# A change to a kernel

A Trainium2 kernel in raw Bass. Each change is traced through the code before it is run; then its result is given, and at the end why.

## The inputs

From the reference program:

~~~python
D_MODEL = 1024
BATCH = 1
SEQ = 256
DEPTH = 2
GRID_W = 64
NA_HEADS = 8
NA_HEAD_DIM = 64
NA_WIDTH = NA_HEADS * NA_HEAD_DIM
NA_KH_MAX = 8
NA_KW = 16
FN_GROUPS = 8
FN_GROUP_DIM = 64
FN_WIDTH = FN_GROUPS * FN_GROUP_DIM
LRU_BLOCKS = 8
LRU_BLOCK_DIM = 64
LRU_WIDTH = LRU_BLOCKS * LRU_BLOCK_DIM
LRU_C = 8.0
CONV_W = 4
CONV_PAD_LEFT = 2
N_BRANCH = 3
BRANCH_WIDTH = 512
SPLITS = [NA_WIDTH, 2 * NA_WIDTH, 3 * NA_WIDTH, 3 * NA_WIDTH + FN_WIDTH,
          3 * NA_WIDTH + FN_WIDTH + LRU_WIDTH, 3 * NA_WIDTH + FN_WIDTH + 2 * LRU_WIDTH]
IN_COLS = 3 * NA_WIDTH + FN_WIDTH + 2 * LRU_WIDTH + N_BRANCH * D_MODEL
D_FF = 3 * D_MODEL
N_EXPERTS = 8
TOP_K = 2
D_FF_EXPERT = D_FF // TOP_K
N_DENSE = (DEPTH + 1) // 2
N_MOE = DEPTH // 2
RMS_EPS = 1e-6
kernel_name = 'hybrid_na_fnet_rglru_moe_encoder'
_drawn_inputs = setup_inputs
def setup_inputs(seed: int = 0) -> dict:
    key = jax.random.key(seed)
    ks = jax.random.split(key, 24)
    f32 = jnp.float32
    def nrm(kk, shape, scale):
        return jax.random.normal(kk, shape, f32) * scale
    a_c = jax.random.uniform(ks[11], (DEPTH, 2, LRU_WIDTH), f32, 0.9, 0.999)
    a_base = a_c ** (1.0 / LRU_C)
    lru_lambda = jnp.log(a_base) - jnp.log1p(-a_base)
    return {
        'x': nrm(ks[0], (BATCH, SEQ, D_MODEL), 1.0),
        'norm_mix_g': 1.0 + nrm(ks[1], (DEPTH, D_MODEL), 0.02),
        'w_in': nrm(ks[2], (DEPTH, D_MODEL, IN_COLS), D_MODEL ** -0.5),
        'b_in': nrm(ks[3], (DEPTH, IN_COLS), 0.02),
        'na_rpb': nrm(ks[4], (DEPTH, NA_HEADS, 2 * NA_KH_MAX - 1, 2 * NA_KW - 1), 0.02),
        'conv_w': nrm(ks[5], (DEPTH, CONV_W, LRU_WIDTH), CONV_W ** -0.5),
        'conv_b': nrm(ks[6], (DEPTH, LRU_WIDTH), 0.02),
        'lru_wa': nrm(ks[7], (DEPTH, 2, LRU_BLOCKS, LRU_BLOCK_DIM, LRU_BLOCK_DIM), LRU_BLOCK_DIM ** -0.5),
        'lru_ba': nrm(ks[8], (DEPTH, 2, LRU_WIDTH), 0.02),
        'lru_wx': nrm(ks[9], (DEPTH, 2, LRU_BLOCKS, LRU_BLOCK_DIM, LRU_BLOCK_DIM), LRU_BLOCK_DIM ** -0.5),
        'lru_bx': nrm(ks[10], (DEPTH, 2, LRU_WIDTH), 0.02),
        'lru_lambda': lru_lambda,
        'w_branch': nrm(ks[12], (DEPTH, N_BRANCH, BRANCH_WIDTH, D_MODEL), BRANCH_WIDTH ** -0.5),
        'w_out': nrm(ks[13], (DEPTH, D_MODEL, D_MODEL), D_MODEL ** -0.5),
        'norm_ffn_g': 1.0 + nrm(ks[14], (DEPTH, D_MODEL), 0.02),
        'ffn_w_gu': nrm(ks[15], (N_DENSE, D_MODEL, 2 * D_FF), D_MODEL ** -0.5),
        'ffn_w_down': nrm(ks[16], (N_DENSE, D_FF, D_MODEL), D_FF ** -0.5),
        'router_w': nrm(ks[17], (N_MOE, D_MODEL, N_EXPERTS), D_MODEL ** -0.5),
        'moe_w_gu': nrm(ks[18], (N_MOE, N_EXPERTS, D_MODEL, 2 * D_FF_EXPERT), D_MODEL ** -0.5),
        'moe_w_down': nrm(ks[19], (N_MOE, N_EXPERTS, D_FF_EXPERT, D_MODEL), D_FF_EXPERT ** -0.5),
        'final_g': 1.0 + nrm(ks[20], (D_MODEL,), 0.02),
    }
def setup_inputs(seed=0):
    import zlib
    import numpy as np
    out = dict(_drawn_inputs(seed))
    spreads = {}
    factors = {'na_rpb': 14.599, 'lru_ba': 26.001, 'lru_bx': 7.631, 'final_g': 8.692}
    for name, (base, spread) in spreads.items():
        noise = np.random.default_rng([zlib.crc32(name.encode()), seed]).standard_normal(out[name].shape)
        drawn = base * np.exp(spread * noise) if base else spread * noise
        out[name] = __import__('jax').numpy.asarray(drawn.astype(out[name].dtype))
    for name, factor in factors.items():
        out[name] = (out[name] * factor).astype(out[name].dtype)
    return out
~~~

## The kernel

This version passes the check below. Parts that the changes do not touch are left out, as marked.

~~~python
import math
from contextlib import ExitStack
import numpy as np
import concourse.bass as bass
from concourse import mybir
F32 = mybir.dt.float32
F32R = mybir.dt.float32r
U32 = mybir.dt.uint32
I32 = mybir.dt.int32
ALU = mybir.AluOpType
ACT = mybir.ActivationFunctionType
AX_X = mybir.AxisListType.X
GELU_C = math.sqrt(2 / math.pi)
P = 128
SEQ, D = 256, 1024
TT = SEQ // P
# ... lines 17 to 19 left out
HEADS, HD = 8, 64
KH_MAX, KW = 8, 16
BR = 512
BC = BR // P
# ... lines 24 to 26 left out
SCALE = HD ** -0.5
# ... lines 28 to 34 left out
RH_MOE = 6
AHEAD = RH - 1
AHEAD_MOE = RH_MOE - 1
# ... lines 38 to 44 left out
U_MIX = U_IN + U_BR + U_OUT
FF_STEPS = D_FF // 512
U_FF = 12 * FF_STEPS
# ... lines 48 to 51 left out
BASE_MOE = 2 * U_MIX + U_FF
AT_F1, AT_F2, AT_LF, AT_LB, AT_GELU, AT_ATT = 8, 12, 16, 25, 34, 28
AT_CONV = 9
UNITS_ATT = [(hp, t) for hp in range(HEADS // 2) for t in range(TT)]
# ... lines 56 to 81 left out
        at = C_DFT + t * SEQ
# ... lines 83 to 90 left out
def build(nc, x, norm_mix_g, w_in, b_in, rpb, conv_w, conv_b, lru_wa, lru_ba, lru_wx, lru_bx,
          lru_lambda, w_branch, w_out, norm_ffn_g, ffn_w_gu, ffn_w_down, router_w, moe_w_gu,
          moe_w_down, final_g, consts, out):
    with ExitStack() as ctx:
        def sb(name, shape, dt=F32):
            return ctx.enter_context(nc.sbuf_tensor(name, shape, dt))
        def sem(name):
            return ctx.enter_context(nc.semaphore(name))
# ... lines 99 to 104 left out
        yh = sb("yh", [P, 3 * BC, SEQ], F32R)
        yl = sb("yl", [P, 3 * BC, SEQ], F32R)
        gates = sb("gates", [P, 3 * KC, SEQ])
        gflat = gates[:, :, :].rearrange("p c s -> p (c s)")
        hn = gflat[:, 0:TT * D].rearrange("p (t d) -> p t d", t=TT)
# ... lines 110 to 154 left out
        last_first = p_t[:, 0, :, :].rearrange("p a s -> p (a s)")
        g_rows = p_t[0:KC, 0, 0, 0:P]
        g_col = col[:, 184:184 + KC]
        ps = ctx.enter_context(nc.psum_tensor("ps", [P, 8, 512], F32))
# ... lines 159 to 170 left out
        O_SP, O_NSP, O_HBA, O_HBX, O_BQ, O_GB = 0, 16, 32, 48, 64, 72
        lam_w = small[:, 96:192].rearrange("p (a b) -> p a b", a=6)
        ss, rms, rinv = small[:, 0:2], small[:, 2:4], small[:, 4:6]
# ... lines 174 to 196 left out
        raw_full = [sem(f"raw_full{i}") for i in range(RAW)]
        mix_full = [sem(f"mix_full{i}") for i in range(RAW_MOE - RAW)]
        hi_done, lo_done, unit_used = sem("hi_done"), sem("lo_done"), sem("unit_used")
        g_in, g_turned, g_ok0 = sem("g_in"), sem("g_turned"), sem("g_ok0")
        first_h, first_l = sem("first_h"), sem("first_l")
        ident_in, const_in, vec_in, rw_in = sem("ident_in"), sem("const_in"), sem("vec_in"), sem("rw_in")
        x_in = [sem(f"x_in{t}") for t in range(TT)]
        bias_in = [sem(f"bias_in{hp}") for hp in range(HEADS // 2)]
        wlru_in, row_in = sem("wlru_in"), sem("row_in")
        vec_t, col_ok, lam_act, col2_ok, zeroed = sem("vec_t"), sem("col_ok"), sem("lam_act"), sem("col2_ok"), sem("zeroed")
        eps_ok, bias_ok = sem("eps_ok"), sem("bias_ok")
        h_ready, squares, rms_ok, normed = sem("h_ready"), sem("squares"), sem("rms_ok"), sem("normed")
        xt_ps, xh_ok, xl_ok, acc_first = sem("xt_ps"), sem("xh_ok"), sem("xl_ok"), sem("acc_first")
        evac_a, evac_d = sem("evac_a"), sem("evac_d")
        f1_ps, ut_a, ut_d, f2_ps, yb_full, yb_h, yb_l = sem("f1_ps"), sem("ut_a"), sem("ut_d"), sem("f2_ps"), sem("yb_full"), sem("yb_h"), sem("yb_l")
        conv_ok, lru_ps, lru_tanh, lru_dec, mult_in, mult_ok, scanned = (
            sem("conv_ok"), sem("lru_ps"), sem("lru_tanh"), sem("lru_dec"), sem("mult_in"), sem("mult_ok"), sem("scanned"))
        gelu_in, gelu_t, yc_ok, yc_h, yc_l = sem("gelu_in"), sem("gelu_t"), sem("yc_ok"), sem("yc_h"), sem("yc_l")
        s_ps, s_max, p_exp, p_norm, pt_ps, pt_ok, av_ps, ya_h, ya_l = (
            sem("s_ps"), sem("s_max"), sem("p_exp"), sem("p_norm"), sem("pt_ps"), sem("pt_ok"), sem("av_ps"), sem("ya_h"), sem("ya_l"))
        merged, mh_ok, ml_ok = sem("merged"), sem("mh_ok"), sem("ml_ok")
        ft_ps = sem("ft_ps")
        gate_low, gate_sum, up_low, up_sum = sem("gate_low"), sem("gate_sum"), sem("up_low"), sem("up_sum")
        silu_ok, prod_ok, ah_ok, al_ok, at_ps = sem("silu_ok"), sem("prod_ok"), sem("ah_ok"), sem("al_ok"), sem("at_ps")
        xt_a, xt_d, lg_ps, g_first, lg_d, w2_ok, mask_ok, comb_ok, pos_ps, cnt_ps, cnt_ok = (
            sem("xt_a"), sem("xt_d"), sem("lg_ps"), sem("g_first"), sem("lg_d"), sem("w2_ok"), sem("mask_ok"), sem("comb_ok"), sem("pos_ps"),
            sem("cnt_ps"), sem("cnt_ok"))
        gw_ok = sem("gw_ok")
        g_route_in, rw_ok, half_acc, h_half = sem("g_route_in"), sem("rw_ok"), sem("half_acc"), sem("h_half")
        y_ok, y_out, y_at_ok, y_added = sem("y_ok"), sem("y_out"), sem("y_at_ok"), sem("y_added")
        y_in = [sem("y_in0"), sem("y_in1")]
        zero_ok = sem("zero_ok")
        rows_out, token_ok, row_ps, row_ok, xr_in = sem("rows_out"), sem("token_ok"), sem("row_ps"), sem("row_ok"), sem("xr_in")
        g_ok, gth_ps, xgh_ok, xgl_ok, gt_ps, gt_ok, slot_zero, ysh_ok, ysl_ok, sc_ps, sc_add = (
            sem("g_ok"), sem("gth_ps"), sem("xgh_ok"), sem("xgl_ok"), sem("gt_ps"), sem("gt_ok"), sem("slot_zero"),
# ... lines 232 to 238 stand in the diff
        def group_end(l, n):
            return BASE_MIX[l] + (4 * (n + 1) if n < len(GROUPS) else U_IN + 2 * (n + 1 - len(GROUPS)))
# ... lines 241 to 246 left out
        def place(u):
            if u < BASE_MOE:
                return raw[:, u % RAW, :], raw_full[u % RAW], 16 * (u // RAW + 1)
            turn, j = (u - BASE_MOE) // RAW_MOE, (u - BASE_MOE) % RAW_MOE
            if j < RAW:
                return raw[:, (BASE_MOE + j) % RAW, :], raw_full[(BASE_MOE + j) % RAW], 16 * ((BASE_MOE + j) // RAW + turn + 1)
            return mix[:, UNIT * (j - RAW):UNIT * (j - RAW + 1)], mix_full[j - RAW], 16 * (turn + 1)
        def halves(u):
            if u in (BASE_FF, BASE_MIX[1]):
                return yhf[:, 0:UNIT], ylf[:, 0:UNIT]
            if u in (BASE_FF + 1, BASE_MIX[1] + 1):
                return yhf[:, 2 * UNIT:3 * UNIT], ylf[:, 2 * UNIT:3 * UNIT]
            if u < BASE_MOE:
                j = (u - 2 if BASE_FF <= u < BASE_MIX[1] else u) % RH
                return w_hi[:, j, :], w_lo[:, j, :]
            j = (u - BASE_MOE) % RH_MOE
            if j < RH:
                return w_hi[:, j, :], w_lo[:, j, :]
            at = UNIT * (j - RH)
            return yhf[:, at:at + UNIT], ylf[:, at:at + UNIT]
# ... lines 267 to 280 left out
        def _(sp):
            def load(base, k, src, i=0, per=0):
# ... lines 283 to 285 left out
                if u >= ring:
                    sp.wait_ge(lo_done, i * per + (u - ring + 1))
                sp.dma_start(dst.rearrange("p (k n) -> p k n", k=src.shape[1]), src).then_inc(arrived, 16)
# ... lines 289 to 292 left out
            def load_tables(l, k):
                if 0 <= k < 4:
                    g, hh = k // 2, k % 2
                    w = (lru_wa, lru_wx)[g]
                    for d in range(2):
                        sp.dma_start(wlru[hh * HD:(hh + 1) * HD, d, g, :, :],
                                     w[l, d, hh::2, :, :].rearrange("m c o -> c m o")).then_inc(wlru_in, 16)
# ... lines 300 to 306 left out
            def load_vectors():
                sp.dma_start(rows_in[0:2 * NB, 0, :], b_in.rearrange("l (j p) -> (l j) p", p=P)).then_inc(vec_in, 16)
                r = 0
                for src, n in ((conv_w.rearrange("l t (m p) -> (l t m) p", p=P), O_CB - O_CW),
# ... lines 311 to 314 left out
                    sp.dma_start(rows_in[r:r + n, 1, :], src).then_inc(vec_in, 16)
                    r += n
                sp.dma_start(cst[:, P:], consts[:, P:]).then_inc(const_in, 16)
                sp.dma_start(rw[:, :, :], router_w[0].rearrange("(c p) e -> p c e", p=P)).then_inc(rw_in, 16)
            def mixer(l):
                if l:
                    sp.wait_ge(s_max, NA * l)
                    sp.wait_ge(lru_ps, 2 * l)
                k = 0
                for g in GROUPS:
                    for r in range(4):
                        load(BASE_MIX[l], k, square(w_in[l], r, g))
                        if l == 0 and k == 0:
                            sp.dma_start(h[:, 1, :], x[0, P:2 * P, :]).then_inc(x_in[1], 16)
# ... lines 329 to 356 left out
            def experts(p):
                base = BASE_MOE + p * E * U_EX
                if p == 0:
                    sp.wait_ge(lo_done, BASE_MOE)
                with sp.Fori(0, E) as e:
# ... lines 362 to 373 left out
            sp.dma_start(h[:, 0, :], x[0, 0:P, :]).then_inc(x_in[0], 16)
# ... lines 375 to 378 left out
            sp.wait_ge(cnt_ok, 1)
            most = sp.value_load(cnt_i[0:1, 0:1], min_val=0, max_val=SEQ)
# ... lines 381 to 387 stand in the diff
        def _(pool):
            def load_row(src, offset, read=None, count=0):
# ... lines 390 to 395 stand in the diff
                n = 2 * BT_SLOTS
                m = cst[:, C_MASK:C_MASK + GRID_W].unsqueeze(1).to_broadcast([P, n, GRID_W])
                pool.tensor_tensor(bias_t[:, n * hp:n * hp + n, :], bias_t[:, n * hp:n * hp + n, :], m,
                                   ALU.add).then_inc(bias_ok, 1)
            def mixer(l):
                load_row(b_in, l * IN_COLS + 2 * BR, normed, 2 * TT * (2 * l + 1))
                for hp in range(HEADS // 2):
                    mask_tables(l, hp)
                load_row(norm_ffn_g, l * D, evac_d, evacs(DVE_EVACS, l, GROUPS.index(V)))
# ... lines 405 to 410 left out
            load_row(norm_mix_g, D, normed, 2 * TT * 2)
            pool.dma_start(g_route[:, :], norm_ffn_g[1].rearrange("(c p) -> p c", p=P),
                           allow_slow_non_contiguous=True).then_inc(g_route_in, 16)
            pool.wait_ge(rw_in, 16)
            pool.wait_ge(g_route_in, 16)
# ... lines 416 to 425 stand in the diff
                pool.wait_ge(gth_ps, 2 * e + 2)
                pool.indirect_dma_start(xrow, None, hn_rows, bass.IndirectOffsetOnAxis(slot_row[:, 0:1], 0)).then_inc(xr_in, 16)
# ... lines 428 to 439 left out
        def _(act):
# ... lines 441 to 445 left out
            def hi(base, k, i=0, per=0):
# ... lines 447 to 452 left out
                act.activation(halves(u)[0], src, ACT.Copy).then_inc(hi_done, 1)
# ... lines 454 to 458 left out
            def last_norm(t):
# ... lines 460 to 465 left out
                act.activation(rms[:, t:t + 1], ss[:, t:t + 1], ACT.Sqrt, scale=1.0 / D,
                               bias=rms_bias[:, t:t + 1]).then_inc(rms_ok, 1)
            def norm(n, t):
                if n == 0:
                    act.wait_ge(x_in[t], 16)
                else:
                    act.wait_ge(h_half if n == 3 else h_ready, 2 * t + 2 if n == 3 else TT * (n - 1) + t + 1)
                act.activation(junk[:, t, :], h[:, t, :], ACT.Square, accum_out=ss[:, t:t + 1]).then_inc(squares, 1)
                act.wait_ge(squares, TT * n + t + 1)
                act.activation(rms[:, t:t + 1], ss[:, t:t + 1], ACT.Sqrt, scale=1.0 / D,
                               bias=eps_t[:, 0:1]).then_inc(rms_ok, 1)
# ... lines 477 to 479 left out
            def first_hi(t, pairs):
                act.wait_ge(g_ok0, 1)
                for r in pairs:
                    act.wait_ge(xt_ps, 2 * t + r // 2 + 1)
                    for c in (2 * r, 2 * r + 1):
                        ins = act.activation(xh[:, c, P * t:P * t + P], first_turned(t, c), ACT.Copy,
                                             scale=g_col[:, c:c + 1])
                    ins.then_inc(first_h, 1)
            def norm_hi(n, t, b):
                act.wait_ge(xt_ps, 4 * n + 2 * t + b + 1)
                act.activation(xh[:, 4 * b:4 * b + 4, P * t:P * t + P],
                               ps[:, 4 + 2 * t + b, :].rearrange("p (c s) -> p c s", c=4), ACT.Copy).then_inc(xh_ok, 1)
# ... lines 492 to 503 left out
            def mixer(l):
# ... lines 505 to 520 left out
                for k in range(U_MIX):
# ... lines 522 to 529 left out
                    if k <= U_IN and k % 4 == 0 and n >= 0 and ACT_EVACS[n]:
# ... lines 531 to 534 left out
                        if g == Q:
                            for m in range(2):
                                i = act.activation(q_t[:, m, :], ps[:, b0, SEQ * m:SEQ * m + SEQ], ACT.Identity,
                                                   scale=SCALE, bias=col2[:, O_BQ + 4 * l + m:O_BQ + 4 * l + m + 1])
# ... lines 539 to 556 left out
                    if k == AT_F2 + 1:
                        act.wait_ge(yb_full, l + 1)
                        act.activation(yhf[:, D:2 * D], lru[:, 2, :], ACT.Copy).then_inc(yb_h, 1)
# ... lines 560 to 592 left out
                    if k == AT_GELU + 2:
                        act.wait_ge(gelu_in, l + 1)
                        act.activation(lru[:, 0, :], lru[:, 0, :], ACT.Tanh, scale=GELU_C).then_inc(gelu_t, 1)
                    if k == AT_GELU + 5:
                        act.wait_ge(yc_ok, l + 1)
                        act.activation(yhf[:, 2 * D:3 * D], lru[:, 1, :], ACT.Copy, scale=0.5).then_inc(yc_h, 1)
                    j = (k - AT_ATT) // 2 if (k - AT_ATT) % 2 == 0 else -1
                    if 2 <= j < NA + 2:
# ... lines 601 to 603 left out
                        act.activation(pt_t[:, :, :].rearrange("p h s -> p (h s)"), ps[:, 7, :],
                                       ACT.Copy).then_inc(pt_ok, 1)
                    if 0 <= j < NA:
                        act.wait_ge(s_max, NA * l + j + 1)
                        for hh in range(2):
                            ins = act.activation(p_t[:, j % 2, hh, :], p_t[:, j % 2, hh, :], ACT.Exp,
                                                 bias=nmax[:, j % 2, hh:hh + 1], accum_out=rsum[:, j % 2, hh:hh + 1])
                        ins.then_inc(p_exp, 1)
# ... lines 612 to 618 stand in the diff
                                act.wait_ge(merged, 4 * l + 2 * dg + b + 1)
                                at = 1024 * dg + 512 * b
                                act.activation(xhf[:, at:at + 512], gflat[:, at:at + 512],
                                               ACT.Copy, scale=0.5).then_inc(mh_ok, 1)
                    if RH <= k + AHEAD < U_MIX:
                        hi(B, k + AHEAD)
            def step_hi(n, dst, i=0, per=0):
                for b in range(2):
                    act.wait_ge(prod_ok, 2 * i * per + (2 * n - 1 + b))
                    act.activation(dst[:, 512 * b:512 * b + 512], prod_t[:, 512 * b:512 * b + 512],
                                   ACT.Copy).then_inc(ah_ok, 1)
            def turned_hi():
                for t in range(TT):
                    act.wait_ge(ft_ps, t + 1)
                    act.activation(yh[:, 0:4, P * t:P * t + P], ps[:, 4 + t, :].rearrange("p (c s) -> p c s", c=4),
                                   ACT.Copy).then_inc(ah_ok, 1)
            def dense():
# ... lines 636 to 641 left out
                def gate_copy(n, half, end, i=0):
                    act.wait_ge(unit_used, i * 12 + end)
                    act.wait_ge(silu_ok, 2 * i + (2 * (n - 1) + half))
                    act.activation(gate_sb, ps[:, 0:2, SEQ:2 * SEQ], ACT.Copy).then_inc(gate_low, 1)
# ... lines 646 to 650 left out
                def up_copy(n, half, end, i=0):
                    act.wait_ge(unit_used, i * 12 + end)
                    act.wait_ge(prod_ok, 2 * i + (2 * (n - 1) + half))
                    act.activation(up_sb, ps[:, 2:4, SEQ:2 * SEQ], ACT.Copy).then_inc(up_low, 1)
# ... lines 655 to 680 left out
            def experts(p):
# ... lines 682 to 686 left out
                def weighted_g(e):
# ... lines 688 to 692 left out
                    for t in range(TT):
                        ins = act.activation(gw_t[:, t, :], g_t[:, 2 * t, :].bitcast(F32), ACT.Copy,
                                             scale=comb[:, t, bass.ds(e, 1)])
                    ins.then_inc(gw_ok, 1)
                def gather_hi(n, e):
                    for b in range(2):
                        act.wait_ge(gth_ps, e * 2 + (2 * n + b + 1))
                        act.activation(xg_h[:, 512 * b:512 * b + 512], ps[:, 6 + b, :], ACT.Copy).then_inc(xgh_ok, 1)
# ... lines 701 to 705 left out
                def rows_hi(n, e, last=False):
                    if not last:
                        act.wait_ge(unit_used, e * U_EX + B)
                    for b in range(2):
# ... lines 710 to 713 left out
                        ins = act.activation(ys_h[:, 512 * b:512 * b + 512], ps[:, 4 + b, :], ACT.Copy,
                                             scale=slot_w)
                        ins.then_inc(ysh_ok, 1)
                def product_hi(e, s):
                    act.wait_ge(at_ps, e * FE_STEPS + at_count(p, s))
                    o = 2048 + 512 * (s % 2)
                    act.activation(yhf[:, o:o + 512], ps[:, 2 * (s % 2), :], ACT.Copy).then_inc(ah_ok, 1)
                def rows_turned(t):
                    act.wait_ge(xt_ps, 4 * 3 + 2 * t + 1)
                    act.activation(xt_3d[:, 0:4, P * t:P * t + P], ps[:, 4, :].rearrange("p (c s) -> p c s", c=4),
                                   ACT.Copy).then_inc(xt_a, 1)
# ... lines 725 to 747 left out
                def turn(e, last):
                    if p:
                        rows_hi(2, e)
                    for k in range(AHEAD_MOE, U_EX + AHEAD_MOE):
# ... lines 752 to 764 left out
                        if k == 21 + AHEAD_MOE and (p or last):
                            act.wait_ge(gt_ps, e + 2 if p else 1)
                            act.activation(gt_t[:, :], ps[:, 6, 0:P], ACT.Copy).then_inc(gt_ok, 1)
                            act.activation(weighted, ps[:, 6, P:2 * P], ACT.Copy, accum_out=slot_w).then_inc(gt_ok, 1)
# ... lines 769 to 794 left out
            mixer(1)
            experts(0)
            with act.If(most[0] > FIRST_SLOTS):
# ... lines 798 to 805 stand in the diff
            links = [0]
            most = []
            def link(ins):
# ... lines 809 to 811 left out
            def lo(base, k, i=0, per=0):
                u = base + k
                dve.wait_ge(hi_done, i * per + (u + 1))
                w_h, w_l = halves(u)
                dve.tensor_tensor(w_l, place(u)[0], w_h.bitcast(F32), ALU.subtract).then_inc(lo_done, 1)
            def weigh(n, halves=range(2)):
                dve.wait_ge(row_in, 16 * {1: 2, 2: 3, 3: 5, 4: 6}[n])
                if n < 4:
                    dve.wait_ge(h_ready, TT * (n - 1) + 1)
# ... lines 821 to 827 stand in the diff
                for half in range(2):
                    q = slice(512 * half, 512 * half + 512)
                    if n == 0:
                        dve.tensor_scalar(hn[:, t, q], h[:, t, q], rinv[:, t:t + 1], None, ALU.mult).then_inc(normed, 1)
                        continue
                    if t == 0:
                        if n < 4:
                            dve.wait_ge(weighed, 2 * (n - 1) + half + 1)
                        src = last_first if n == 4 and half == 0 else hn[:, 0, q]
                        dve.tensor_scalar(hn[:, 0, q], src, rinv[:, 0:1], None, ALU.mult).then_inc(out_ok if n == 4 else normed, 1)
                        continue
                    dve.scalar_tensor_tensor(out=hn[:, t, q], in0=h[:, t, q], scalar=rinv[:, t:t + 1],
                                             in1=row[:, q], op0=ALU.mult, op1=ALU.mult).then_inc(out_ok if n == 4 else normed, 1)
# ... lines 841 to 844 left out
            def first_lo(t, pairs):
                for r in pairs:
                    dve.wait_ge(first_h, 4 * t + r + 1)
                    for c in (2 * r, 2 * r + 1):
                        at = (slice(None), c, slice(P * t, P * t + P))
# ... lines 850 to 852 left out
            def norm_lo(n, t, b):
                dve.wait_ge(xh_ok, 4 * (n - 1) + 2 * t + b + 1)
                at = (slice(None), slice(4 * b, 4 * b + 4), slice(P * t, P * t + P))
                dve.tensor_tensor(xl[at], ps[:, 4 + 2 * t + b, :].rearrange("p (c s) -> p c s", c=4),
                                  xh[at].bitcast(F32), ALU.subtract).then_inc(xl_ok, 1)
# ... lines 858 to 908 left out
            def mixer(l):
# ... lines 910 to 924 left out
                for k in range(U_MIX):
# ... lines 926 to 995 left out
                    if k == AT_F2 + 2:
                        dve.wait_ge(yb_h, l + 1)
                        dve.tensor_tensor(ylf[:, D:2 * D], lru[:, 2, :], yhf[:, D:2 * D].bitcast(F32),
                                          ALU.subtract).then_inc(yb_l, 1)
                    j = (k - AT_ATT) // 2 if (k - AT_ATT) % 2 == 0 else -1
                    if 0 <= j < NA:
                        hp, t = UNITS_ATT[j]
                        dve.wait_ge(s_ps, NA * l + j + 1)
                        dve.wait_ge(bias_ok, 4 * l + hp + 1)
# ... lines 1005 to 1007 left out
                        bias = bias_t[:, 2 * hp * BT_SLOTS:2 * (hp + 1) * BT_SLOTS, :]\
# ... lines 1009 to 1014 left out
                    if 1 <= j < NA + 1:
                        b2 = (j - 1) % 2
                        dve.wait_ge(p_exp, NA * l + j)
                        link(dve.reciprocal(rrec[:, b2, :], rsum[:, b2, :]))
                        for hh in range(2):
                            i = dve.tensor_scalar(p_t[:, b2, hh, :], p_t[:, b2, hh, :], rrec[:, b2, hh:hh + 1], None,
                                                  ALU.mult)
                        i.then_inc(p_norm, 1)
# ... lines 1023 to 1030 stand in the diff
                            t_3d = t_buf.rearrange("p (m s) -> p m s", m=BC)
                            a_3d = lru[:, 0, :].rearrange("p (m s) -> p m s", m=BC)
                            dve.wait_ge(lru_dec, 2 * (2 * l + d) + 2)
# ... lines 1034 to 1071 left out
                    if k == AT_GELU + 7:
                        dve.wait_ge(yc_h, l + 1)
                        dve.scalar_tensor_tensor(out=ylf[:, 2 * D:3 * D], in0=lru[:, 1, :], scalar=0.5,
                                                 in1=yhf[:, 2 * D:3 * D].bitcast(F32), op0=ALU.mult,
                                                 op1=ALU.subtract).then_inc(yc_l, 1)
# ... lines 1077 to 1099 left out
                    for dg in range(2):
                        if k == U_IN + 6 * (dg + 1) + 1:
                            for b in range(2):
                                dve.wait_ge(mh_ok, 4 * l + 2 * dg + b + 1)
                                at = 1024 * dg + 512 * b
                                dve.scalar_tensor_tensor(out=xlf[:, at:at + 512], in0=gflat[:, at:at + 512], scalar=0.5,
                                                         in1=xhf[:, at:at + 512].bitcast(F32), op0=ALU.mult,
                                                         op1=ALU.subtract).then_inc(ml_ok, 1)
# ... lines 1108 to 1173 left out
            def experts(p):
                B = BASE_MOE + p * E * U_EX
                def product_rows(s, e):
                    dve.wait_ge(unit_used, e * U_EX + (B + (8, 16, 28)[s]))
                    dve.wait_ge(silu_ok, e * FE_STEPS + ff_count(p, 0, s))
                    dve.wait_ge(prod_ok, e * FE_STEPS + (ff_count(p, 0, s) - 1))
                    if s or p:
                        dve.wait_ge(at_ps, e * FE_STEPS + (at_count(p, s) - 1))
                    dve.tensor_tensor(prod_t[:, 0:512], ps[:, 2 * (s % 2) + 1, :], silu_t[:, 0:512],
                                      ALU.mult).then_inc(prod_ok, 1)
                def product_lo(s, e):
                    dve.wait_ge(ah_ok, e * FE_STEPS + ff_count(p, 0, s))
                    o = 2048 + 512 * (s % 2)
                    dve.tensor_tensor(ylf[:, o:o + 512], ps[:, 2 * (s % 2), :], yhf[:, o:o + 512].bitcast(F32),
                                      ALU.subtract).then_inc(al_ok, 1)
# ... lines 1189 to 1191 left out
                def gather_lo(n, e):
                    for b in range(2):
                        dve.wait_ge(xgh_ok, e * 2 + (2 * n + b + 1))
                        dve.tensor_tensor(xg_l[:, 512 * b:512 * b + 512], ps[:, 6 + b, :],
                                          xg_h[:, 512 * b:512 * b + 512].bitcast(F32), ALU.subtract).then_inc(xgl_ok, 1)
                def rows_lo(n, e, bs=range(2)):
                    for b in bs:
                        dve.wait_ge(ysh_ok, e * 2 + (2 * (n - 1) + b + 1))
                        dve.scalar_tensor_tensor(out=ys_l[:, 512 * b:512 * b + 512], in0=ps[:, 4 + b, :], scalar=slot_w,
                                                 in1=ys_h[:, 512 * b:512 * b + 512].bitcast(F32), op0=ALU.mult,
                                                 op1=ALU.subtract).then_inc(ysl_ok, 1)
# ... lines 1203 to 1208 left out
                if p == 0:
# ... lines 1210 to 1227 left out
                    top_two(1)
                    link(dve.tensor_tensor(wtop[:, :, 1:2], top8[:, :, 1:2], top8[:, :, 0:1], ALU.subtract))
# ... lines 1230 to 1236 stand in the diff
                dve.memset(slot_w, 0.0).then_inc(slot_zero if p else y_ok, 1 if p else 2)
                if p:
                    for k in range(AHEAD_MOE):
# ... lines 1240 to 1247 stand in the diff
                def turn(e, last):
                    if p:
                        rows_lo(2, e)
                    elif last:
# ... lines 1252 to 1259 stand in the diff
                            lo(B, k, e, U_EX)
                        if last and p == 0 and k == 5:
                            most.append(dve.value_load(cnt_i[0:1, 0:1], min_val=0, max_val=SEQ))
                        if k == 6 + AHEAD_MOE and not last:
# ... lines 1264 to 1271 stand in the diff
                            combine(COMBINE.index(k - AHEAD_MOE))
                        if k == 12 + AHEAD_MOE:
# ... lines 1274 to 1281 stand in the diff
                            gather_lo(E * p + 1, e)
                with dve.Fori(0, E - 1) as e:
                    turn(e, False)
# ... lines 1285 to 1292 left out
                rows_lo(tail, 0, range(1, 2))
                dve.wait_ge(sc_add, 4 * tail - 3)
                weigh(4, range(1))
# ... lines 1296 to 1301 stand in the diff
                limit = cst[:, C_LIMIT:C_LIMIT + E * TT].rearrange("p (t e) -> p t e", t=TT)
                base = cst[:, C_BASE:C_BASE + E * TT].rearrange("p (t e) -> p t e", t=TT)
                link(dve.tensor_tensor(at, pos[:, :, 0:E], base, ALU.add))
# ... lines 1305 to 1310 left out
            def combine(j):
# ... lines 1312 to 1315 left out
                for half in range(2):
                    q = slice(512 * half, 512 * half + 512)
# ... lines 1318 to 1320 left out
            def add_half(t, half):
# ... lines 1322 to 1325 left out
                else:
                    dve.wait_ge(unit_used, BASE_MOE)
                q = slice(512 * half, 512 * half + 512)
                dve.tensor_tensor(h[:, t, q], ps[:, 4 + 2 * t + half, :], h[:, t, q], ALU.add).then_inc(h_half, 1)
            def inverse(t):
                dve.wait_ge(rms_ok, TT * 3 + t + 1)
                link(dve.reciprocal(rinv[:, t:t + 1], rms[:, t:t + 1]))
            def normalize(t, half):
                dve.wait_ge(row_in, 16 * 5)
                q = slice(512 * half, 512 * half + 512)
                dve.scalar_tensor_tensor(out=hn[:, t, q], in0=h[:, t, q], scalar=rinv[:, t:t + 1], in1=row[:, q],
                                         op0=ALU.mult, op1=ALU.mult).then_inc(normed, 1)
# ... lines 1338 to 1356 left out
            def route_weights():
                dve.wait_ge(w2_ok, 1)
                dve.tensor_tensor(oh1, mask[:, :, 0:E], oh2, ALU.subtract)
                link(dve.tensor_scalar(wtop[:, :, 3:4], wtop[:, :, 2:3], 1.0, None, ALU.add))
                link(dve.reciprocal(wtop[:, :, 4:5], wtop[:, :, 3:4]))
# ... lines 1362 to 1376 left out
            dense()
            mixer(1)
            experts(0)
# ... lines 1380 to 1387 stand in the diff
            def mm3(dst, ah, al, bh, bl, first, last):
                mm(dst, ah, bh, start=first, stop=False, skip_group_check=True)
                mm(dst, ah, bl, start=False, stop=False, skip_group_check=True)
                return mm(dst, al, bh, start=False, stop=last, skip_group_check=True)
            def split(base, k, i=0, per=0):
                u = base + k
                pe.wait_ge(lo_done, i * per + (u + 1))
                return halves(u)
# ... lines 1396 to 1521 left out
            def mixer(l):
# ... lines 1523 to 1533 left out
                for k in range(4, U_MIX - 4):
# ... lines 1535 to 1563 left out
                    for d, at in ((0, AT_LF), (1, AT_LB)):
                        if k == at:
# ... lines 1566 to 1571 left out
                            for g in range(2):
                                for m in range(BC):
                                    for hh in range(2):
                                        q = slice(HD * hh, HD * hh + HD)
                                        ins = mm(ps[q, 4 + 2 * g + m // 2, SEQ * (m % 2):SEQ * (m % 2) + SEQ],
# ... lines 1577 to 1579 left out
                    if 0 <= j < NA:
                        hp, t = UNITS_ATT[j]
# ... lines 1582 to 1587 left out
                        for hh in range(2):
                            q = slice(HD * hh, HD * hh + HD)
                            ins = mm(ps[:, 4 + hh, 0:SEQ], q_t[q, hp, P * t:P * t + P], k_t[q, hp, :],
                                     start=True, stop=True)
                        ins.then_inc(s_ps, 1)
# ... lines 1593 to 1604 stand in the diff
                    if 2 <= j < NA + 2:
                        pe.wait_ge(p_norm, NA * l + j - 1)
                        if j > 2:
                            pe.wait_ge(pt_ok, NA * l + j - 2)
                        for hh in range(2):
                            for kt in range(TT):
                                at = SEQ * hh + P * kt
                                ins = pe.transpose(ps[:, 7, at:at + P], p_t[:, j % 2, hh, P * kt:P * kt + P], ident)
# ... lines 1613 to 1682 left out
            def pick_tile(t, half):
                pe.wait_ge(normed, 2 * (TT * 3 + t) + half + 1)
# ... lines 1685 to 1864 left out
~~~

## The check

Each version is built for the chip and then run in the instruction-level simulator with its race detector on. The run must end, and the outputs must be finite and agree with the reference within bounds. A version can fail by a data race, a semaphore race, a deadlock, NaN or inf, wrong values, a read of memory that it has not written, or a refusal by the build. The simulator fills memory that was never written with NaN and refuses most reads of bytes that still belong to an earlier tile.

## Change 1, to the kernel above

~~~diff
--- before.py
+++ after.py
@@ -232,7 +232,8 @@
             sem("ysh_ok"), sem("ysl_ok"), sem("sc_ps"), sem("sc_add"))
         weighed = sem("weighed")
         half_down, half_sq, half_ok = sem("half_down"), sem("half_sq"), sem("half_ok")
-        out_ok, stored = sem("out_ok"), sem("stored")
+        out_ok, out_act, inv_ok, stored = sem("out_ok"), sem("out_act"), sem("inv_ok"), sem("stored")
+        last_weighed = sem("last_weighed")
         dve_link, act_link = sem("dve_link"), sem("act_link")
         ACT_EVACS = [g not in (UF, V) for g in GROUPS] + [False] * len(BRANCHES)
         DVE_EVACS = [g < GATE0 for g in GROUPS] + [True] * len(BRANCHES)
@@ -381,7 +382,7 @@
             with sp.If(most > FIRST_SLOTS):
                 experts(1)
             for t in range(TT):
-                sp.wait_ge(out_ok, 2 * t + 1)
+                sp.wait_ge((out_act, out_ok)[t], 1)
                 sp.dma_start(out[0, t * P:(t + 1) * P, 0:512], hn[:, t, 0:512]).then_inc(stored, 16)
             sp.wait_ge(stored, 16 * 2 * TT)
         @block.gpsimd
@@ -390,6 +391,10 @@
                 if read is not None:
                     pool.wait_ge(read, count)
                 pool.dma_start(row[:, :], bass.AP(src.tensor, offset, [[0, P], [1, D]])).then_inc(row_in, 16)
+            def lo(u):
+                pool.wait_ge(hi_done, u + 1)
+                w_h, w_l = halves(u)
+                pool.tensor_tensor(w_l, place(u)[0], w_h.bitcast(F32), ALU.subtract).then_inc(lo_done, 1)
             def mask_tables(l, hp):
                 pool.wait_ge(const_in, 16)
                 pool.wait_ge(bias_in[hp], 16 * 4 * (l + 1))
@@ -416,10 +421,12 @@
             pool.tensor_tensor(rw[:, :, :], rw[:, :, :], g_route[:, :].unsqueeze(2).to_broadcast([P, KC, E]),
                                ALU.mult).then_inc(rw_ok, 1)
             mixer(1)
-            load_row(final_g, 0, normed, 2 * TT * 4)
             for t in range(TT):
+                lo(BASE_MOE + t)
                 pool.wait_ge(normed, 2 * (TT * 3 + t + 1))
                 pool.dma_start(hn_rows[P * t:P * t + P, :], hn[:, t, :]).then_inc(rows_out, 16)
+            lo(BASE_MOE + TT)
+            load_row(final_g, 0, normed, 2 * TT * 4)
             pool.wait_ge(rows_out, 16 * TT)
             for e in range(E - 1):
                 pool.wait_ge(row_ok, e + 1)
@@ -612,7 +619,7 @@
                     if j >= 4 and j % 2 == 0 and j - 3 < NA:
                         hp = (j - 3) // 2
                         act.wait_ge(av_ps, NA * l + j - 2)
-                        act.activation(yh[:, hp, :], ps[:, 6, 0:SEQ], ACT.Copy).then_inc(ya_h, 1)
+                        act.activation(yh[:, hp, :], ps[:, 6, SEQ * (hp % 2):SEQ * (hp % 2) + SEQ], ACT.Copy).then_inc(ya_h, 1)
                     for dg in range(2):
                         if k == U_IN + 6 * (dg + 1) + 1:
                             for b in range(2):
@@ -798,8 +805,13 @@
                 experts(1)
             for t in range(TT):
                 last_norm(t)
+            act.wait_ge(inv_ok, 1)
+            for half in range(2):
+                q = slice(512 * half, 512 * half + 512)
+                act.activation(hn[:, 0, q], hn[:, 0, q] if half else last_first, ACT.Copy,
+                               scale=rinv[:, 0:1]).then_inc(out_act, 1)
             for t in range(TT):
-                act.wait_ge(out_ok, 2 * t + 2)
+                act.wait_ge((out_act, out_ok)[t], 2)
                 act.dma_start(out[0, t * P:(t + 1) * P, 512:1024], hn[:, t, 512:1024]).then_inc(stored, 16)
         @block.vector
         def _(dve):
@@ -821,7 +833,7 @@
                 for half in halves:
                     q = slice(512 * half, 512 * half + 512)
                     dve.tensor_tensor(last_first if n == 4 and half == 0 else hn[:, 0, q], h[:, 0, q], row[:, q],
-                                      ALU.mult).then_inc(weighed, 1)
+                                      ALU.mult).then_inc(last_weighed if n == 4 and half else weighed, 1)
             def norm(n, t):
                 dve.wait_ge(rms_ok, TT * n + t + 1)
                 link(dve.reciprocal(rinv[:, t:t + 1], rms[:, t:t + 1]))
@@ -1023,8 +1035,8 @@
                     if j >= 4 and j % 2 == 0 and j - 3 < NA:
                         hp = (j - 3) // 2
                         dve.wait_ge(ya_h, 4 * l + hp + 1)
-                        dve.tensor_tensor(yl[:, hp, :], ps[:, 6, 0:SEQ], yh[:, hp, :].bitcast(F32),
-                                          ALU.subtract).then_inc(ya_l, 1)
+                        dve.tensor_tensor(yl[:, hp, :], ps[:, 6, SEQ * (hp % 2):SEQ * (hp % 2) + SEQ],
+                                          yh[:, hp, :].bitcast(F32), ALU.subtract).then_inc(ya_l, 1)
                     for d, at in ((0, AT_LF), (1, AT_LB)):
                         t_buf = uf_t[:, :] if d else lru[:, 2, :]
                         if k == at + 5:
@@ -1230,7 +1242,6 @@
                     dve.tensor_tensor(wtop[:, :, 1:2], wtop[:, :, 1:2], rinv.unsqueeze(2), ALU.mult).then_inc(lg_d, 1)
                     slot_table(1)
                     normalize(1, 1)
-                    lo(B, 0)
                 else:
                     dve.wait_ge(gw_ok, 1)
                     build_g(p, 0)
@@ -1240,8 +1251,7 @@
                         lo(B, k)
                 gather_lo(E * p, 0)
                 if p == 0:
-                    lo(B, 1)
-                    lo(B, 2)
+                    dve.wait_ge(lo_done, BASE_MOE + TT + 1)
                     lo(B, 3)
                     lo(B, 4)
                     most_slots()
@@ -1252,8 +1262,8 @@
                         route_weights()
                         combine_rows()
                     for k in range(AHEAD_MOE, U_EX + AHEAD_MOE):
-                        if k == 28 + AHEAD_MOE:
-                            product_rows(2, e)
+                        if k in (8 + AHEAD_MOE, 16 + AHEAD_MOE, 28 + AHEAD_MOE):
+                            product_rows((k - AHEAD_MOE) // 10, e)
                         if k == 30 + AHEAD_MOE:
                             product_lo(2, e)
                         if k < U_EX or not last:
@@ -1264,8 +1274,6 @@
                             if p:
                                 dve.wait_ge(gw_ok, e + 2)
                             build_g(p, e + 1)
-                        if k == 8 + AHEAD_MOE:
-                            product_rows(0, e)
                         if p and k in (9 + AHEAD_MOE, 10 + AHEAD_MOE):
                             scatter_add(2, e, (range(0, 2), range(2, 4))[k - 9 - AHEAD_MOE])
                         if p == 0 and last and k - AHEAD_MOE in COMBINE:
@@ -1274,8 +1282,6 @@
                             product_lo(0, e)
                             if p == 0 and not last:
                                 rows_of_slots(e)
-                        if k == 16 + AHEAD_MOE:
-                            product_rows(1, e)
                         if k == 20 + AHEAD_MOE:
                             product_lo(1, e)
                         if k == 30 + AHEAD_MOE and not last:
@@ -1296,6 +1302,7 @@
                 dve.wait_ge(half_sq, TT * (p + 1))
                 dve.tensor_scalar(rms_bias, ss_half, 1.0 / D, EPS, ALU.mult, ALU.add).then_inc(half_ok, 1)
                 scatter_add(tail, 0, range(2, 4))
+                dve.wait_ge(weighed, 5 + p)
                 dve.wait_ge(sc_add, 4 * tail)
             def combine_rows():
                 at = y_at[:, :, 0, :]
@@ -1380,8 +1387,10 @@
             with dve.If(most[0] > FIRST_SLOTS):
                 experts(1)
             weigh(4, range(1, 2))
-            for t in range(TT):
-                norm(4, t)
+            dve.wait_ge(last_weighed, 1)
+            dve.wait_ge(rms_ok, TT * 4 + 1)
+            dve.reciprocal(rinv[:, 0:1], rms[:, 0:1]).then_inc(inv_ok, 1)
+            norm(4, 1)
         @block.tensor
         def _(pe):
             mm = pe.matmul
@@ -1593,12 +1602,13 @@
                     if 3 <= j < NA + 3:
                         hp, t = UNITS_ATT[j - 3]
                         pe.wait_ge(pt_ok, NA * l + j - 2)
-                        if hp >= 1 and t == 0:
-                            pe.wait_ge(ya_l, 4 * l + hp)
+                        if hp >= 2 and t == 0:
+                            pe.wait_ge(ya_l, 4 * l + hp - 1)
                         for kt in range(TT):
                             for hh in range(2):
                                 hd = 2 * hp + hh
-                                ins = mm(ps[HD * hh:HD * hh + HD, 6, P * t:P * t + P],
+                                at = SEQ * (hp % 2) + P * t
+                                ins = mm(ps[HD * hh:HD * hh + HD, 6, at:at + P],
                                          v_t[:, kt, HD * hd:HD * hd + HD], pt_t[:, hh, P * kt:P * kt + P],
                                          start=(kt == 0), stop=(kt == TT - 1))
                         ins.then_inc(av_ps, 1)
~~~

### Trace

1. Hunks, in order.
- New semaphores `out_act`, `inv_ok`, `last_weighed`.
- SP stores tile 0 on `out_act`, tile 1 on `out_ok`.
- Pool gains `lo(u)`, called for BASE_MOE, +1 and +2 around the `hn_rows` stores; the `final_g` row load moves after them.
- ACT reads head-pair sums from `ps[:, 6, SEQ*(hp%2):...]`.
- ACT does the final scaling of tile 0 in two halves and increments `out_act`.
- `weigh(4)` half 1 increments `last_weighed`.
- DVE reads the same alternating halves of bank 6.
- DVE drops `lo(B, 0..2)` and waits `lo_done >= BASE_MOE + TT + 1`.
- `product_rows(0..2)` move ahead of `lo` in their iteration.
- A `weighed` wait of `5 + p` is added at the end of experts.
- The DVE tail becomes one reciprocal with `inv_ok`, then `norm(4, 1)`.
- PE writes alternating halves of bank 6 and waits `ya_l` one head pair less.

2. Can Pool's `lo_done` increments meet a wait meant for DVE's? Pool waits `hi_done >= BASE_MOE + 1`. In `experts(0)` SP stands at `sp.wait_ge(lo_done, BASE_MOE)` before its expert loop. If, as the loop suggests, unit BASE_MOE is loaded there, ACT's `hi` cannot precede the last DVE `lo` of the mixer. The load and `hi` bodies are partly left out. Pool then counts +1, +2, +3 in order, and DVE's `lo(B, 3)` stands behind `dve.wait_ge(lo_done, BASE_MOE + TT + 1)`, with TT = 2 giving +3. The increments form a single chain on the printed lines.

3. Can that new wait hang? Pool needs `normed` 14 for t = 0 and 16 for t = 1. DVE's `normalize(1, 1)`, the last of these, is issued before `gather_lo(E*p, 0)` and the wait. Unit 0 is needed by PE, and Pool produces it without needing `normed`. Units +1 and +2 need only the two stores issued and ACT's `hi`. No printed line makes those `hi` calls depend on DVE's later work. No cycle shows.

4. Is the Pool operand legal? `halves` and `place` return SBUF slices for these units, and no PSUM is involved. The subtract has the same shapes and dtypes as DVE's. The raw slot is released by `lo_done`, and the written `w_l` slot was released before `hi_done` if `hi` waits for its ring slot; that wait is in left-out lines.

5. The `final_g` load comes later. Its overwrite of `row` still waits `normed` 16. No earlier reader needs the sixth row, so the move is harmless.

6. `product_rows((k - AHEAD_MOE) // 10, e)`: offsets 8, 16, 28 give s = 0, 1, 2. At offset 8, k = 13, DVE waits `unit_used` for eight units before doing `lo(13)`. Units 0 to 7 had their low parts at k <= 12. At 16 and 28 the margin is the same five units. PE does not need the delayed `lo` for the awaited units.

7. Tail. `weighed` gets two for `weigh(1)`, two for `weigh(2)`, and one for half 0 of `weigh(4)` in each experts pass. Norm 3 uses `inverse`/`normalize`, so 5 is met in `experts(0)` and 6 in `experts(1)`. If a left-out line called `weigh(3)` the count would only be higher, so there is no hang. `last_first` is therefore complete before DVE's later `inv_ok`. Half 1 is complete by `dve.wait_ge(last_weighed, 1)`. `rms_ok` 9 covers tile 0. ACT waits `inv_ok` 1, then writes both halves of `hn[:, 0]`. `out_act` reaches 1 for SP and 2 for ACT's own store. `out_ok` reaches 2 from `norm(4, 1)` alone, matching waits 1 and 2. The in-place second half has equal input and output ranges. The tail balances.

8. Bank 6, by hand, l = 0. PE, unit j-3:
- j = 3: unit 0, hp 0, columns 0:128. j = 4: unit 1, hp 0, 128:256.
- j = 5: unit 2, hp 1, t = 0, columns 256:384. The guard is now `if hp >= 2 and t == 0`, so no `ya_l` wait is made.
- j = 7: hp 2, columns 0:128, waits `ya_l >= 1`, so hp 0 has been read.
- j = 9: hp 3, columns 256:384, waits `ya_l >= 2`.
Column reuse is correct. The accumulation bits are also sound: each group ends with kt = 1 before the next group's start in that bank and quadrants.

9. Is the PE write at j = 5 ordered with the reads of hp 0 in the same bank? ACT at j = 4 does, in order: `pt_ok` reaches 3, the two Exp activations on `s_max` 5, then after `av_ps` 2 the copy of `ps[:, 6, 0:256]` with `ya_h`. DVE then reads the same columns and gives `ya_l` 1.
PE's printed wait at j = 5 is `pt_ok >= 3`. ACT issues that increment before the Exp and before the copy. So PE may write columns 256:384 of bank 6, partitions 0 to 127, while ACT or DVE reads columns 0:256 of the same partitions.

10. Does something else order them? The transpose on PE with `p_norm` comes after the AV product in the body, and p_norm precedes `ya_l` on DVE anyway. A scores wait at j = 5 is among left-out lines; the natural one, `s_max` 5, is also given before DVE's read. `split` needs low parts prepared AHEAD units earlier; RH is left out, but a ring of four or five puts that before iteration j = 4. None of the printed lines closes it. The removed wait was the closing one.

11. Does disjointness of columns help? The Trainium skill's PSUM page says two engines on the same bank and 32-partition quadrant at once collide whether or not the bytes are the same, TensorE write against ScalarE or VectorE read included, and that reads return wrong data. Different quadrants would be safe, but here both sides cover all four. The same pattern recurs at hp 2 against hp 1's reads and hp 3 against hp 2's.

12. How firm is this? The printed `first_lo` may read one pair in a bank while `first_hi` reads the next pair, which would be two readers and no write. At j = 5 one side is a write. Column-wise everything is double-buffered properly, so values would be right if the detector looked only at bytes, and that remains the way to pass.

13. Forecast: the lead fault is the unordered PE write to bank 6 beside ACT's and DVE's reads of its other half, first at hp = 1 of layer 0. The Pool `lo` chain, the product moves and the tail close on the printed lines. A PSUM bank conflict is expected, with a pass as the alternative if only overlapping columns count.

Verdict before the run: it fails with a data race (chance of passing: 43 in 100).

### Result

The version failed with a data race.

~~~text
PsumBankConflict: PSUM bank conflict (core 0): PE WRITE(ps) and the earlier Activation READ(ps) both use PSUM bank 6, partitions 0-31, and nothing orders them: the earlier instruction is Activation instruction #136 and engine PE is only synchronized with Activation instructions through #133.
Prior Instruction I-1523 : ACT Activation wait:S[av_ps]>=2 out=[dt.float32r@yh_set:[[3072, 128], [1, 256]]] in=[dt.float32@ps_set+3072:[[4096, 128], [1, 256]], 0, 1, 0] func=ActivationFunctionType.Copy  update:S[ya_h]++1
Current Instruction I-6133 :  PE Matmult wait:S[pt_ok]>=3 out=[dt.float32@ps_set+3328:[[4096, 64], [1, 128]]] in=[dt.float32@pt_t_set:[[512, 128], [1, 128]], dt.float32@mix_set+5248:[[13328, 128], [1, 64]]] start_tensor_calc=True stop_tensor_calc=False tile_size=(128, 64) tile_position=(0, 0) 
~~~

## Trying a fix

Step 9 found it: I-1523, ACT's copy of `ps[:, 6, 0:SEQ]` behind `av_ps` 2, is unordered with I-6133, PE's first hp 1 write at offset 3328, behind `pt_ok` 3. PE must wait for `ya_l` of the preceding head pair, since both halves share bank 6.

~~~diff
--- before.py
+++ after.py
@@ -1603,6 +1603,6 @@
                         hp, t = UNITS_ATT[j - 3]
                         pe.wait_ge(pt_ok, NA * l + j - 2)
-                        if hp >= 2 and t == 0:
-                            pe.wait_ge(ya_l, 4 * l + hp - 1)
+                        if hp >= 1 and t == 0:
+                            pe.wait_ge(ya_l, 4 * l + hp)
                         for kt in range(TT):
                             for hh in range(2):
~~~

`ya_l` 4 * l + hp follows DVE's subtract, which itself waited for ACT's `ya_h`, so both reads of the preceding head pair end before PE writes the other half of bank 6. The alternating columns remain. DVE issues that subtract one j earlier and the passing kernel had the same wait, so a new deadlock is unlikely. The risk is a second fault that stopping in the mixer hid, in Pool's `lo` chain or the final scaling on ACT. Chance of passing: 77 in 100.

The patched version passed the check.

The run confirms that restoring the hp 1 guard and its `ya_l` count cures the fault, and the check found no second fault behind it; the patched version was not run on a chip. It gives up the overlap of one head pair's products with the preceding pair's reads, which leaves the alternating columns without use. The Pool `lo` chain and the final scaling passed only along with the rest, so no run proves either alone.

## Why change 1 failed

The rule is that PSUM accesses by two engines must be ordered by bank and 32-partition quadrant, not by address; the Trainium skill's PSUM page gives it. Before the change, `if hp >= 1 and t == 0` with `pe.wait_ge(ya_l, 4 * l + hp)` protected these lines. DVE increments `ya_l` after waiting `ya_h`, so both reads had finished. A chip would be harmed too if the accesses overlapped in time: that page says such a pair raises `PSUM_COLLISION`.

The trace in hindsight. Steps 9 and 11 decided it: the copy follows the third `pt_ok`, and disjoint columns do not help.

One false detail, in step 1: "`product_rows(0..2)` move ahead of `lo`". Only 0 and 1 move; `product_rows(2, e)` already stood before `lo`.

Steps 2 and 4, and step 10's scores wait and ring size, rested on left-out lines. Step 12's remark on `first_lo` guessed at an unprinted layout. The message settles step 10, since nothing ordered PE after ACT's copy, and step 12's doubt that only overlapping bytes might count.

ACT's read is the one named; DVE's read as a second conflict was not reported on its own.

To carry over. When a change double-buffers data inside one PSUM bank and relaxes a wait, check that every other engine's access to that bank and quadrant is still ordered with the new write, even where the columns are disjoint.
